# A change to a kernel

A Trainium2 kernel in Tile. Each change is traced through the code before it is run; then its result is given, and at the end why.

## The inputs

From the reference program:

~~~python
D_MODEL = 2048
BATCH = 1
SEQ = 256
DEPTH = 1
GLA_VALUE_WIDTH = D_MODEL // 2
GLA_HEADS = 4
GLA_DV = GLA_VALUE_WIDTH // GLA_HEADS
GLA_DK = GLA_DV // 2
GLA_KEY_WIDTH = GLA_HEADS * GLA_DK
GLA_GATE_RANK = 16
GLA_GATE_NORMALIZER = 16.0
HGRN_WIDTH = D_MODEL // 2
HGRN_EXPAND = 128
HGRN_HEADS = HGRN_WIDTH // HGRN_EXPAND
HGRN_DV = HGRN_WIDTH // HGRN_HEADS
CHUNK = 64
D_FF = 5504
EPS = 1e-6
SPLIT_SIZES = (
    GLA_KEY_WIDTH,
    GLA_KEY_WIDTH,
    GLA_VALUE_WIDTH,
    GLA_VALUE_WIDTH,
    GLA_GATE_RANK,
    HGRN_WIDTH,
    HGRN_WIDTH,
    HGRN_WIDTH,
    HGRN_WIDTH,
    D_MODEL,
    D_MODEL,
)
IN_WIDTH = 2 * GLA_KEY_WIDTH + 2 * GLA_VALUE_WIDTH + GLA_GATE_RANK + 4 * HGRN_WIDTH + 2 * D_MODEL
kernel_name = "hybrid_gla_hgrn2_macaron_sandwich"
_drawn_inputs = setup_inputs
def setup_inputs(seed: int = 0) -> dict:
    key = jax.random.key(seed)
    ks = jax.random.split(key, 24)
    def dense(k, shape, fan_in):
        return jax.random.normal(k, shape, jnp.float32) * (fan_in ** -0.5)
    def gain(k, shape):
        return 1.0 + 0.05 * jax.random.normal(k, shape, jnp.float32)
    return {
        "x": jax.random.normal(ks[0], (BATCH, SEQ, D_MODEL), jnp.float32),
        "ffn1_pre_norm": gain(ks[1], (DEPTH, D_MODEL)),
        "ffn1_w_gate": dense(ks[2], (DEPTH, D_MODEL, D_FF), D_MODEL),
        "ffn1_w_up": dense(ks[3], (DEPTH, D_MODEL, D_FF), D_MODEL),
        "ffn1_w_down": dense(ks[4], (DEPTH, D_FF, D_MODEL), D_FF),
        "ffn1_post_norm": gain(ks[5], (DEPTH, D_MODEL)),
        "mix_pre_norm": gain(ks[6], (DEPTH, D_MODEL)),
        "w_in": dense(ks[7], (DEPTH, D_MODEL, IN_WIDTH), D_MODEL),
        "gla_w_gk_up": dense(ks[8], (DEPTH, GLA_GATE_RANK, GLA_KEY_WIDTH), GLA_GATE_RANK),
        "gla_b_gk": 0.02 * jax.random.normal(ks[9], (DEPTH, GLA_KEY_WIDTH), jnp.float32),
        "gla_norm": gain(ks[10], (DEPTH, GLA_DV)),
        "hgrn_lb_logits": 0.1 * jax.random.normal(ks[11], (DEPTH + 1, HGRN_WIDTH), jnp.float32),
        "hgrn_norm": gain(ks[12], (DEPTH, HGRN_DV)),
        "w_branch_gla": dense(ks[13], (DEPTH, GLA_VALUE_WIDTH, D_MODEL), GLA_VALUE_WIDTH),
        "w_branch_hgrn": dense(ks[14], (DEPTH, HGRN_WIDTH, D_MODEL), HGRN_WIDTH),
        "b_branch_gates": 0.02 * jax.random.normal(ks[15], (DEPTH, 2, D_MODEL), jnp.float32),
        "w_out": dense(ks[16], (DEPTH, D_MODEL, D_MODEL), D_MODEL),
        "mix_post_norm": gain(ks[17], (DEPTH, D_MODEL)),
        "ffn2_pre_norm": gain(ks[18], (DEPTH, D_MODEL)),
        "ffn2_w_gate": dense(ks[19], (DEPTH, D_MODEL, D_FF), D_MODEL),
        "ffn2_w_up": dense(ks[20], (DEPTH, D_MODEL, D_FF), D_MODEL),
        "ffn2_w_down": dense(ks[21], (DEPTH, D_FF, D_MODEL), D_FF),
        "ffn2_post_norm": gain(ks[22], (DEPTH, D_MODEL)),
    }
def setup_inputs(seed=0):
    import zlib
    import numpy as np
    out = dict(_drawn_inputs(seed))
    spreads = {}
    factors = {'gla_b_gk': 8.0, 'hgrn_lb_logits': 8.0, 'b_branch_gates': 8.0, 'ffn2_post_norm': 3.583}
    for name, (base, spread) in spreads.items():
        noise = np.random.default_rng([zlib.crc32(name.encode()), seed]).standard_normal(out[name].shape)
        drawn = base * np.exp(spread * noise) if base else spread * noise
        out[name] = __import__('jax').numpy.asarray(drawn.astype(out[name].dtype))
    for name, factor in factors.items():
        out[name] = (out[name] * factor).astype(out[name].dtype)
    return out
~~~

## The kernel

This version passes the check below. Parts that the changes do not touch are left out, as marked.

~~~python
from contextlib import ExitStack
import concourse.bass as bass
import concourse.tile as tile
from concourse import mybir
from concourse._compat import with_exitstack
F32 = mybir.dt.float32
F32R = mybir.dt.float32r
BF16 = mybir.dt.bfloat16
U8 = mybir.dt.uint8
AF = mybir.ActivationFunctionType
ALU = mybir.AluOpType
AX = mybir.AxisListType
P = 128
D = 2048
NT = 2
KT = D // P
DFF = 5504
FKT = DFF // P
EPS = 1e-6
CB = 512
GATE_NORMALIZER = 16.0
LEVELS = (1, 2, 4, 8, 16, 32, 64)
TAIL = 4
LINE = 256
RW = -(-2 * (16 + CB) * 4 // LINE) * LINE // 4
STEPS = ((3, 2, 2, 2), (6, 2, 2, 2))
RING = 5
AHEAD = 3
SUMS = (1, 3, 4, 6)
O_GQ, O_GK, O_GV, O_GO, O_CODE = 0, 512, 1024, 2048, 3072
O_HQ, O_HF, O_HI, O_HO, O_ZG, O_ZH = 3088, 4112, 5136, 6160, 7184, 9232
class Side:
    def __init__(self):
        self.light, self.heavy, self.due = [], [], False
    def _step(self, queue, g):
        try:
            next(g)
        except StopIteration:
            queue.remove(g)
    def spawn(self, g):
        self.light.append(g)
        self._step(self.light, g)
    def pump(self):
        for g in list(self.light):
            self._step(self.light, g)
        self.due = len(self.heavy) < 2 or not self.due
        if self.due:
            for g in self.heavy[:2]:
                self._step(self.heavy, g)
    def flush(self):
        while self.light:
            for g in list(self.light):
                self._step(self.light, g)
    def until(self, ready):
        while not ready():
            self.pump()
@with_exitstack
def kernel_body(ctx: ExitStack, tc: tile.TileContext, a: dict, out: bass.AP):
    nc = tc.nc
    side = Side()
    const = ctx.enter_context(tc.tile_pool(name="const", bufs=1))
    hpool = ctx.enter_context(tc.tile_pool(name="hpool", bufs=1))
    tpool = ctx.enter_context(tc.tile_pool(name="tpool", bufs=1))
    ring = ctx.enter_context(tc.tile_pool(name="ring", bufs=RING))
    rows = ctx.enter_context(tc.tile_pool(name="rows", bufs=3))
    small = ctx.enter_context(tc.tile_pool(name="small", bufs=4))
    work = ctx.enter_context(tc.tile_pool(name="work", bufs=2))
    psum = ctx.enter_context(tc.tile_pool(name="psum", bufs=8, space=bass.MemoryType.PSUM))
    uid, last = [0], [None]
    def nm(s):
        uid[0] += 1
        return f"{s}_{uid[0]}"
    def ps_tile(s="ps"):
        return psum.tile([P, CB], F32, tag="ps", name=nm(s))
    h = [[hpool.tile([P, CB], F32, name=f"h{t}_{n}") for n in range(4)] for t in range(NT)]
    nhalf = const.tile([P, 4], F32, name="nhalf")
    nc.vector.memset(nhalf, -0.5)
    warm = const.tile([P, 1], F32, name="warm")
    wcol = const.tile([P, KT], F32, name="wcol")
    ident = const.tile([P, P], F32, name="ident")
    nc.scalar.dma_start(ident, a["c_ident"])
    small.tile([P, 32], F32, tag="fill", name="fill", bufs=1)
    def ring_alloc(w):
        hi, lo = [ring.tile([P, RW], F32R, tag=s, name=nm(s))[:, :2 * w]
                  .rearrange("p (i c) -> p i c", i=2) for s in ("whi", "wlo")]
        return [(hi, lo)]
    def wload(src: bass.AP, w: int, apart=False):
        raw = ring.tile([P, RW], F32, tag="raw", name=nm("raw"))[:, :2 * w].rearrange(
            "p (i c) -> p i c", i=2)
        for i in range(2) if apart else [slice(0, 2)]:
            nc.sync.dma_start(raw[:, i, :], src[:, i, :])
        return raw, apart
    def wchunk(src: bass.AP, w: int, alloc=ring_alloc, raw=None):
        raw, apart = raw or wload(src, w)
        parts = alloc(w)
        if len(parts) == 1:
            hi, lo = parts[0]
            for i in range(2) if apart else [slice(0, 2)]:
                split_into(hi[:, i, :], lo[:, i, :], raw[:, i, :])
            return [(hi[:, i, :], lo[:, i, :]) for i in range(2)]
        for i, (hi, lo) in enumerate(parts):
            split_into(hi, lo, raw[:, i, :])
        return parts
    def split_into(hi, lo, src):
        last[0] = nc.scalar.activation(hi, src, AF.Copy)
        nc.vector.tensor_tensor(lo, src, hi.bitcast(F32), op=ALU.subtract)
    def mm3(ps, x, w, start, stop):
        (xhi, xlo), (whi, wlo) = x, w
        nc.tensor.matmul(ps, lhsT=xhi, rhs=whi, start=start, stop=False)
        nc.tensor.matmul(ps, lhsT=xlo, rhs=whi, start=False, stop=False)
        nc.tensor.matmul(ps, lhsT=xhi, rhs=wlo, start=False, stop=stop)
    def gemm_block(w_dram, c0, w, lhs, nkt=KT, held=None, raws=(), ready=()):
        raws, ready = list(raws), list(ready)
        nb = -(-w // CB)
        pss = [[ps_tile(f"mm{t}") for _ in range(nb)] for t in range(NT)]
        def chunk(k0, alloc):
            if ready:
                return ready.pop(0)
            raw = raws.pop(0) if raws else None
            return wchunk(w_dram[k0 * P:(k0 + 2) * P, c0:c0 + w].rearrange("(k p) c -> p k c", p=P),
                          w, alloc, raw)
        def mm(t, k0, parts):
            for i, part in enumerate(parts):
                kt = k0 + i
                x = lhs(t, kt)
                for j, ps in enumerate(pss[t]):
                    sl = slice(j * (w // nb), (j + 1) * (w // nb))
                    mm3(ps[:, :w // nb], x, (part[0][:, sl], part[1][:, sl]),
                        kt == 0, kt == nkt - 1)
# ... lines 130 to 146 left out
    def operand_sums(x, new_part, out):
        yield
        n = len(SUMS)
        groups = [(slice(2 * u0, 2 * u1 + 1, 2 * (u1 - u0)), slice(g, g + 2))
                  for g, (u0, u1) in zip(range(0, n, 2), zip(SUMS[::2], SUMS[1::2]))]
        free = []
        def view():
            if not free:
                t = row_tile("sums")
                free.extend(t[:, i, :n * P].rearrange("p (k c) -> p k c", c=P) for i in range(3))
            return free.pop(0)
        ab = []
        for t in range(NT):
            for i in range(2):
                ab.append(view())
                for k, g in groups:
                    k = slice(k.start + i, k.stop + i, k.step)
                    nc.vector.tensor_tensor(ab[-1][:, g, :], x[0][t][:, k, :].bitcast(F32),
                                            x[1][t][:, k, :].bitcast(F32), op=ALU.add)
                yield
        a11, a12, a21, a22 = ab
        d, s2, s3, s4 = [view() for _ in range(4)]
        nc.vector.tensor_tensor(d, a22, a21, op=ALU.subtract)
        nc.vector.scalar_tensor_tensor(s2, d, -1.0, a11, op0=ALU.mult, op1=ALU.subtract)
        yield
        nc.vector.tensor_tensor(s3, a11, a21, op=ALU.subtract)
        nc.vector.tensor_tensor(s4, a12, s2, op=ALU.add)
        for name, s in (("d", d), ("s2", s2), ("s3", s3), ("s4", s4)):
            yield
            hi, lo = [new_part(i).rearrange("p i c -> p (i c)")[:, :n * P]
                      .rearrange("p (k c) -> p k c", c=P) for i in range(2)]
            split_into(hi, lo, s)
            out[name] = hi, lo
    def gemm_pair(ws, c0, w, lhs, sums, ready):
        c = [[ps_tile(f"c{t}{i}") for i in range(2)] for t in range(NT)]
        p = {}
        begun = set()
        nu = KT // 2
        def part(name, u):
            hi, lo = sums[name]
            i = SUMS.index(u)
            return hi[:, i, :], lo[:, i, :]
        def product(ps, x, wp, key, stop=False):
            mm3(ps[:, :w], x, wp, key not in begun, stop)
            begun.add(key)
        def block(i, kt):
            return ws[i][kt * P:(kt + 1) * P, c0:c0 + w]
        def load(i, k0, c0=c0, w=w):
            return wload(ws[i][k0 * P:(k0 + 2) * P, c0:c0 + w].rearrange("(k p) c -> p k c", p=P), w)
        def split(i, k0, c0=c0, w=w):
            return wchunk(None, w, raw=load(i, k0, c0, w))
        def add(o, x, y, op=ALU.add):
            nc.vector.tensor_tensor(o, x, y, op=op)
        for u in range(nu):
            k0 = 2 * u
            last_sum = u == SUMS[-1]
            if u not in SUMS:
                if u or not ready:
                    ready = [split(0, k0)] + ([split(1, k0)] if u == nu - 1 else [])
                if u == nu - 1:
                    p1, p5, p6, p7 = [p[s][:, :w] for s in ("p1", "p5", "p6", "p7")]
                    t0, t1 = row_tile("psum"), row_tile("psum")
                    r00, ru, r10 = [t0[:, i, :w] for i in range(3)]
                    r01, r11 = [t1[:, i, :w] for i in range(2)]
                    nc.scalar.copy(r00, p1)
                    add(ru, r00, p6)
                    add(r10, ru, p7)
                    add(t1[:, 0:2, :w], t0[:, 1:3, :w],
                        p5.unsqueeze(1).broadcast_to([P, 2, w]))
                for i in range(2):
                    parts = ready.pop(0) if ready else split(i, k0)
                    for t in range(NT):
                        for j in range(2):
                            product(c[t][i], lhs(t, k0 + j), parts[j], (t, i),
                                    u == nu - 1 and j == 1)
                    side.pump()
                continue
            ra, rb = [ring.tile([P, RW], F32, tag="raw", name=nm("raw"))[:, :2 * w]
                      .rearrange("p (i c) -> p i c", i=2) for _ in range(2)]
            wsum, hi, lo = [row_tile(n, d)[:, :, :w] for n, d in
                            (("wsum", F32), ("wsumh", F32R), ("wsuml", F32R))]
            nc.sync.dma_start(ra[:, 0, :], block(0, k0))
            nc.sync.dma_start(ra[:, 1, :], block(1, k0 + 1))
            for i in range(2):
                nc.sync.dma_start(wsum[:, i, :], block(1, k0))
                nc.gpsimd.dma_start(wsum[:, i, :], block(i, k0 + i), accum_op=ALU.add)
            nc.sync.dma_start(rb[:, 1, :], block(0, k0 + 1))
            first = wchunk(None, w, raw=(ra, False))
            add(rb[:, 0, :], wsum[:, 0, :], ra[:, 1, :])
            add(wsum[:, 2, :], rb[:, 0, :], rb[:, 1, :])
            second = wchunk(None, w, raw=(rb, False))
            split_into(hi, lo, wsum)
            third = [(hi[:, i, :], lo[:, i, :]) for i in range(3)]
            if not p:
                for name in ("p1", "p6", "p5", "p7"):
                    p[name] = ps_tile(name)
            product(p["p1"], lhs(0, k0), first[0], "p1", last_sum)
            product(c[0][1], part("s4", u), first[1], (0, 1))
            product(c[0][0], lhs(0, k0 + 1), second[1], (0, 0))
            side.pump()
            product(p["p6"], part("s2", u), second[0], "p6", last_sum)
            product(p["p5"], part("d", u), third[0], "p5", last_sum)
            product(p["p7"], part("s3", u), third[1], "p7", last_sum)
            product(c[1][0], lhs(1, k0 + 1), third[2], (1, 0))
            side.pump()
# ... lines 252 to 254 left out
        for (t, i), x, op in (((0, 0), r00, ALU.add), ((1, 0), r10, ALU.add),
                              ((0, 1), r01, ALU.subtract), ((1, 1), r11, ALU.subtract)):
            add(c[t][i][:, :w], c[t][i][:, :w], x, op)
        return *[[c[t][i] for t in range(NT)] for i in range(2)], ready
    def row_tile(s, dt=F32):
        return rows.tile([P, 3, CB], dt, tag="row", name=nm(s))
    def load_bcast(t, name, n, after):
        with tc.issue_after(after.ins):
            nc.scalar.dma_start(t, a[name][:, n * CB:(n + 1) * CB].broadcast_to([P, CB]))
    def rstd(ss, n, width, tag):
        v = small.tile([P, width], F32, tag=f"{tag}v", name=nm("v"))
        nc.gpsimd.tensor_scalar(v, ss, 1.0 / n, EPS, op0=ALU.mult, op1=ALU.add)
        r = small.tile([P, width], F32, tag=f"{tag}r", name=nm("r"))
        nc.gpsimd.tensor_tensor(r, v, nhalf[:, :width], op=ALU.pow)
        return r
    def transpose4(dst_ps, src, n=4):
        for i in range(n):
            nc.tensor.transpose(dst_ps[:, i * P:(i + 1) * P], src[:, i * P:(i + 1) * P], ident)
    def tiles4(x):
        return x.rearrange("p (k c) -> p k c", c=P)
    def new_xT():
        x = [None] * NT, [None] * NT, [0] * NT
        for t in range(NT):
            alloc_xT(x, t)
        return x
    def alloc_xT(x, t):
        for part, s in zip(x, ("xhi", "xlo")):
            part[t] = tpool.tile([P, KT, P], F32R, tag=f"{s}{t}", name=nm(f"{s}{t}"))
    def lhs_of(x):
        def lhs(t, kt):
            side.until(lambda: x[2][t] > kt)
            return x[0][t][:, kt, :], x[1][t][:, kt, :]
        return lhs
    def to_T(x, t, n, src):
        ps = ps_tile()
        transpose4(ps, src)
        sl = slice(4 * n, 4 * n + 4)
        split_into(x[0][t][:, sl, :], x[1][t][:, sl, :], tiles4(ps))
        x[2][t] = 4 * n + 4
    def rstd4(ss, scale, tag):
        c = 1.0 / (D * scale * scale)
        v = small.tile([P, 4], F32, tag=f"{tag}v", name=nm("v"))
        nc.gpsimd.tensor_tensor(v[:, 0:1], ss[:, 0:1], ss[:, 1:2], op=ALU.add)
        nc.gpsimd.tensor_tensor(v[:, 1:2], v[:, 0:1], ss[:, 2:3], op=ALU.add)
        nc.gpsimd.tensor_scalar(v[:, 2:3], v[:, 1:2], c, EPS / (scale * scale),
                                op0=ALU.mult, op1=ALU.add)
        nc.gpsimd.tensor_scalar(v[:, 3:4], ss[:, 3:4], c, v[:, 2:3], op0=ALU.mult, op1=ALU.add)
        r = small.tile([P, 1], F32, tag=f"{tag}r", name=nm("r"))
        nc.gpsimd.tensor_tensor(r, v[:, 3:4], nhalf[:, :1], op=ALU.pow)
        return r
    def square(src, ss, n):
        sq = work.tile([P, CB], BF16, tag="sq", name=nm("sq"), bufs=1)
        nc.scalar.activation(sq, src, AF.Square, accum_out=ss[:, n:n + 1])
    def first_norm(x, rs, wcol):
        ss = [small.tile([P, 4], F32, tag="ss2", name=nm("ss2")) for _ in range(NT)]
        def piece(t, n):
            ps = ps_tile()
            transpose4(ps, h[t][n])
            for k in range(4 * n, 4 * n + 4):
                hi, lo, src = x[0][t][:, k, :], x[1][t][:, k, :], ps[:, k % 4 * P:(k % 4 + 1) * P]
                w = wcol[:, k:k + 1]
                nc.scalar.activation(hi, src, AF.Copy, scale=w)
                nc.vector.scalar_tensor_tensor(lo, src, w, hi.bitcast(F32),
                                               op0=ALU.mult, op1=ALU.subtract)
            x[2][t] = 4 * n + 4
        def squares(*tns):
            for t, n in tns:
                square(h[t][n], ss[t], n)
# ... lines 323 to 339 left out
    def out_proj(w_dram, nkt, lhs, post, scale, pre, homes, following):
        acc = [[None] * 4 for _ in range(NT)]
        wpost, wpre, free = [], [], []
        nxt, rs, ready = ([None] * NT, [None] * NT, [0] * NT), [None, None], []
        def load(kt, hf, alloc=ring_alloc):
            return wchunk(w_dram[kt * P:(kt + 1) * P, hf * 1024:(hf + 1) * 1024]
                          .rearrange("p (n c) -> p n c", n=2), CB, alloc)
        def mm(t, n, kt, parts):
            if acc[t][n] is None:
                acc[t][n] = ps_tile(f"acc{t}{n}")
            mm3(acc[t][n], lhs(t, kt), parts[n % 2], kt == 0, kt == nkt - 1)
        order = [(kt, hf) for hf in range(2) for kt in range(2)]
        order += [(kt, hf) for kt in range(2, nkt - TAIL) for hf in range(2)]
        for i, (kt, hf) in enumerate(order):
# ... lines 354 to 358 left out
                        t3 = row_tile("row")
# ... lines 360 to 367 left out
        tail = [[(kt, load(kt, hf, homes[hf * TAIL + i]))
                 for i, kt in enumerate(range(nkt - TAIL, nkt))] for hf in range(2)]
        def finish(t, ss):
            r1 = rstd4(ss, scale, "n1")
            def settle(n):
                nc.vector.scalar_tensor_tensor(h[t][n], acc[t][n], r1, h[t][n],
                                               op0=ALU.mult, op1=ALU.add)
            if pre is None:
                for n in range(4):
                    settle(n)
                    eng = nc.sync if n % 2 else nc.scalar
                    eng.dma_start(out[t * P:(t + 1) * P, n * CB:(n + 1) * CB], h[t][n])
                return
            ss2 = small.tile([P, 4], F32, tag="ss2", name=nm("ss2"))
            alloc_xT(nxt, t)
            us = []
            def ahead(n):
                settle(n)
                u = work.tile([P, CB], F32, tag="tmp", name=nm("u"), bufs=3)
                nc.vector.tensor_tensor(u, h[t][n], wpre[n], op=ALU.mult)
                us.append(u)
            ahead(0)
            ahead(1)
            for n, steps in enumerate(STEPS[t]):
                for _ in range(steps):
                    yield
                to_T(nxt, t, n, us[n])
                if n < 2:
                    ahead(n + 2)
                else:
                    for m in (2 * n - 4, 2 * n - 3):
                        square(h[t][m], ss2, m)
            rs[t] = rstd4(ss2, 1.0, f"n2{t}")
        for t in range(NT):
            ss = small.tile([P, 4], F32, tag="ss", name=nm("ss"))
# ... lines 403 to 412 left out
            side.spawn(finish(t, ss))
        return nxt, rs, ready
    def ffn(pre, x, rs, post, pre_next, begin=None, ready=(), following=None):
        with ExitStack() as fctx:
            fwork = fctx.enter_context(tc.tile_pool(name=nm("fwork"), bufs=2, reuse_waits="tile"))
            fpool = fctx.enter_context(tc.tile_pool(name=nm("fpool"), bufs=1, reuse_waits="tile"))
            raws = begin() if begin else ()
            def held(w):
                hi, lo = [fpool.tile([P, 2, w], F32R, tag="hT", name=nm("held"), bufs=11)
                          for _ in range(2)]
                return [(hi, lo)]
            xl = lhs_of(x)
            hT, sums = [], {}
            def new_part(i):
                s = ("hkhi", "hklo")[i]
                return fwork.tile([P, 2, NT * P], F32R, tag=s, name=nm(s), bufs=4)
            def finish(t, f0, w, u, s):
                hn = fwork.tile([P, CB], F32, tag="hn", name=nm("hn"))
                nc.vector.scalar_tensor_tensor(hn[:, :w], u[:, :w], rs[t], s[:, :w],
                                               op0=ALU.mult, op1=ALU.mult)
                yield
                tp = ps_tile()
                transpose4(tp, hn, w // P)
                nc.scalar.activation(hT[f0 // CB][:, :w // P, t * P:(t + 1) * P],
                                     tiles4(tp[:, :w]), AF.Copy)
            for f0 in range(0, DFF, CB):
# ... lines 439 to 447 left out
                for t in range(NT):
                    st = fwork.tile([P, CB], F32, tag="silu", name=nm("silu"))
# ... lines 450 to 454 left out
                hT.append(fpool.tile([P, 4, NT * P], F32, tag="hT", name=nm("hT"), bufs=11))
                for t in range(NT):
                    side.spawn(finish(t, f0, w, u[t], s[t]))
            parts = {}
            def lhs(t, kt):
                g2 = kt // 2
                if g2 not in parts:
                    n = min(2, FKT - g2 * 2)
                    hi, lo = new_part(0), new_part(1)
                    c = g2 % 2 * 2
                    split_into(hi[:, :n, :], lo[:, :n, :], hT[g2 // 2][:, c:c + n, :])
                    parts[g2] = hi, lo
                hi, lo = parts[g2]
                return hi[:, kt % 2, t * P:(t + 1) * P], lo[:, kt % 2, t * P:(t + 1) * P]
            def in_x(i):
                def alloc(w):
                    s = ("xhi1", "xlo1")[i]
                    t = tpool.tile([P, KT, P], F32R, tag=s, name=nm("held"))
                    v = t.rearrange("p k c -> p (k c)").rearrange("p (s i c) -> p s i c", s=2, i=2)
                    return [(v[:, 0], v[:, 1])]
                return alloc
            homes = [in_x(0), in_x(1)] + [ring_alloc] * 2 + [held] * 4
            return out_proj(a[pre + "_w_down"], FKT, lhs, post, 0.5, pre_next, homes, following)
    def mixer(x, rs, ready, following):
        xl = lhs_of(x)
        w_in = a["w_in"]
        with ExitStack() as mctx:
            mp = mctx.enter_context(tc.tile_pool(name="mp", bufs=1, reuse_waits="tile"))
            mp.tile([P, 56], F32, name="mfill")
            b2 = mctx.enter_context(tc.tile_pool(name="b2", bufs=1, reuse_waits="tile"))
            oT, state = {}, {}
            def blk(s, dt=F32):
                return b2.tile([P, CB], dt, tag="b", name=nm(s), bufs=30)
            def held(w):
                return [(blk("held", F32R), blk("held", F32R)) for _ in range(2)]
            q = gemm_block(w_in, O_GQ, CB, xl, held=held, ready=ready)
            diag = mp.tile([P, P], U8, name="diag")
# ... lines 492 to 496 left out
            masks = mp.tile([P, masked, 4, 64], U8, name="masks")
# ... lines 498 to 506 left out
            lb = mp.tile([P, 8], F32, name="lb")
            lc = mp.tile([P, 8], F32, name="lc")
            lm = mp.tile([P, 8], F32, name="lm")
# ... lines 510 to 520 left out
            gnorm = mp.tile([P, 256], F32, name="gnorm")
            nc.scalar.dma_start(gnorm, a["gla_norm"].broadcast_to([P, 256]))
            hnorm = mp.tile([P, P], F32, name="hnorm")
            nc.scalar.dma_start(hnorm, a["hgrn_norm"].broadcast_to([P, P]))
            gk = mp.tile([17, CB], F32, name="gk")
# ... lines 526 to 528 left out
            for t in range(NT):
                r = mp.tile([P, 1], F32, name=f"rq{t}")
                nc.vector.tensor_scalar_mul(r, rs[t], float(P) ** -0.5)
                rq.append(r)
            def transposed(src, dst):
                yield
                tp = ps_tile()
                transpose4(tp, src)
                nc.scalar.copy(dst, tp)
            def scaled(ps, sc, s):
                dst = blk(s)
                nc.scalar.activation(dst, ps, AF.Copy, scale=sc)
                return dst
            def silu(ps, r, sg):
                nc.scalar.activation(sg, ps, AF.Sigmoid, scale=r)
                nc.vector.scalar_tensor_tensor(sg, ps, r, sg, op0=ALU.mult, op1=ALU.mult)
                return sg
            def gate(ps, r, normw, width, s):
                sg = silu(ps, r, blk(s))
                v = sg.rearrange("p (h c) -> p h c", c=width)
                nc.vector.tensor_tensor(
                    v, v, normw.unsqueeze(1).broadcast_to([P, CB // width, width]), op=ALU.mult)
                return sg
            def spawn_T(srcs, s):
                dsts = []
                for src in srcs:
                    dsts.append(blk(s))
                    side.spawn(transposed(src, dsts[-1]))
                return dsts
            def attention(t, qT, kT, fT, vs, gates, dv, br, b0):
# ... lines 559 to 571 left out
                    def halves(x):
                        v = x.rearrange("p (b s c) -> p b s c", s=2, c=c)
                        return v[:, :, 0, :], v[:, :, 1, :]
# ... lines 575 to 621 left out
                for b in range(nb):
# ... lines 623 to 644 left out
                    ss = small.tile([P, hpb], F32, tag="oss", name=nm("oss"))
# ... lines 646 to 662 left out
            def o_lhs(br):
                def lhs(t, kt):
                    hi, lo = oT[br, t, kt // 4]
                    return hi[:, kt % 4, :], lo[:, kt % 4, :]
                return lhs
            def branch_gate(off, row, n):
                bt = blk("bg")
                nc.scalar.dma_start(
                    bt, a["b_branch_gates"][row:row + 1, n * CB:(n + 1) * CB].broadcast_to([P, CB]))
                z = gemm_block(w_in, off + n * CB, CB, xl)
                sz = []
                for t in range(NT):
                    s = blk("sz")
                    nc.vector.scalar_tensor_tensor(s, z[t], rs[t], bt, op0=ALU.mult, op1=ALU.add)
                    nc.scalar.activation(s, s, AF.Sigmoid)
                    sz.append(s)
                return sz
# ... lines 680 to 778 left out
            def merge(t, n, b):
                s, m = szs[n][t], ms[n][t]
                nc.vector.tensor_tensor(s, b, s, op=ALU.mult)
                nc.vector.tensor_tensor(m, m, s, op=ALU.add)
                yield
                to_T(mT, t, n, m)
# ... lines 785 to 792 left out
    wrow = work.tile([P, CB], F32, tag="tmp", name="wrow", bufs=3)[:KT, :P]
    nc.scalar.dma_start(wrow, a["ffn1_pre_norm"][0].rearrange("(k p) -> k p", p=P))
    x, rs = new_xT(), [None, None]
    def begin():
        raws = []
        def load_h(*ns):
            for n in ns:
                for t in range(NT):
                    nc.sync.dma_start(h[t][n], a["x"][t * P:(t + 1) * P, n * CB:(n + 1) * CB])
        def load_w(*cs):
            for c in cs:
                raws.append(wload(a["ffn1_w_gate"][2 * c * P:2 * (c + 1) * P, :CB]
                                  .rearrange("(k p) c -> p k c", p=P), CB, apart=c == 0))
# ... lines 806 to 812 left out
        idle = work.tile([P, CB], F32R, tag="tmp", name="idle", bufs=3)
        nc.gpsimd.memset(idle.bitcast(F32), 0.0)
        ps = ps_tile()
        for _ in range(7):
# ... lines 817 to 822 left out
    def first_of(w_dram, c0):
        def chunk(i):
            return wchunk(w_dram[2 * i * P:2 * (i + 1) * P, c0:c0 + CB]
                          .rearrange("(k p) c -> p k c", p=P), CB)
        return chunk
    x, rs, ready = ffn("ffn1", x, rs, "ffn1_post_norm", "mix_pre_norm", begin,
                       following=first_of(a["w_in"], O_GQ))
    x, rs, ready = mixer(x, rs, ready, first_of(a["ffn2_w_gate"], 0))
    ffn("ffn2", x, rs, "ffn2_post_norm", None, ready=ready)
    side.flush()
_ROWS = ["ffn1_pre_norm", "ffn1_post_norm", "mix_pre_norm", "gla_b_gk", "gla_norm", "hgrn_norm",
         "mix_post_norm", "ffn2_pre_norm", "ffn2_post_norm", "hgrn_lb_logits"]
_MATS = ["x", "ffn1_w_gate", "ffn1_w_up", "ffn1_w_down", "w_in", "gla_w_gk_up", "w_branch_gla",
         "w_branch_hgrn", "b_branch_gates", "w_out", "ffn2_w_gate", "ffn2_w_up", "ffn2_w_down"]
def _constants():
    import numpy as np
    i = np.arange(P)
    masks = []
    for c in [c for c in LEVELS if c < 32]:
        right = i[i % (2 * c) >= c]
        masks.append(np.equal.outer(i // (2 * c), right // (2 * c)) & (i % (2 * c) < c)[:, None])
    return {"c_ident": np.eye(P, dtype=np.float32), "c_masks": np.stack(masks).astype(np.float32)}
def kernel(**inputs):
# ... lines 846 to 858 left out
    for name, v in given.items():
        arrays[f"in_{name}_dram"] = v
        args[name] = nc.dram_tensor(f"in_{name}_dram", v.shape, _mybir.dt.from_np(v.dtype),
                                    kind="ExternalInput").ap()
    shape = tuple(inputs["x"].shape)
    o = nc.dram_tensor("out_0_dram", shape[1:], _mybir.dt.from_np(_np.dtype("float32")),
# ... lines 865 to 870 left out
~~~

## The check

Each version is built for the chip and then run in the instruction-level simulator with its race detector on. The run must end, and the outputs must be finite and agree with the reference within bounds. A version can fail by a data race, a semaphore race, a deadlock, NaN or inf, wrong values, a read of memory that it has not written, or a refusal by the build. The simulator fills memory that was never written with NaN and refuses most reads of bytes that still belong to an earlier tile. Tile gives a tile its slot at its first write; tiles of one tag take their slots in the order in which the code first writes them, while other ready work may be reordered; a deadlock over slots is found when the kernel is built.

## Change 1, to the kernel above

~~~diff
--- before.py
+++ after.py
@@ -26,7 +26,9 @@
 STEPS = ((3, 2, 2, 2), (6, 2, 2, 2))
 RING = 5
 AHEAD = 3
-SUMS = (1, 3, 4, 6)
+SUMS = (2, 4, 6)
+DSUMS = (3, 6, 9, 12, 15)
+DTAIL = 7
 O_GQ, O_GK, O_GV, O_GO, O_CODE = 0, 512, 1024, 2048, 3072
 O_HQ, O_HF, O_HI, O_HO, O_ZG, O_ZH = 3088, 4112, 5136, 6160, 7184, 9232
 class Side:
@@ -144,11 +146,14 @@
                 side.pump()
             side.flush()
         return pss if nb > 1 else [ps[0] for ps in pss]
+    def four_sums(a11, a12, a21, a22, d, s2, s3, s4):
+        nc.vector.tensor_tensor(d, a22, a21, op=ALU.subtract)
+        nc.vector.scalar_tensor_tensor(s2, d, -1.0, a11, op0=ALU.mult, op1=ALU.subtract)
+        nc.vector.tensor_tensor(s3, a11, a21, op=ALU.subtract)
+        nc.vector.tensor_tensor(s4, a12, s2, op=ALU.add)
     def operand_sums(x, new_part, out):
         yield
         n = len(SUMS)
-        groups = [(slice(2 * u0, 2 * u1 + 1, 2 * (u1 - u0)), slice(g, g + 2))
-                  for g, (u0, u1) in zip(range(0, n, 2), zip(SUMS[::2], SUMS[1::2]))]
         free = []
         def view():
             if not free:
@@ -159,103 +164,107 @@
         for t in range(NT):
             for i in range(2):
                 ab.append(view())
-                for k, g in groups:
-                    k = slice(k.start + i, k.stop + i, k.step)
-                    nc.vector.tensor_tensor(ab[-1][:, g, :], x[0][t][:, k, :].bitcast(F32),
-                                            x[1][t][:, k, :].bitcast(F32), op=ALU.add)
+                k = slice(2 * SUMS[0] + i, None, 2 * (SUMS[1] - SUMS[0]))
+                nc.vector.tensor_tensor(ab[-1], x[0][t][:, k, :].bitcast(F32),
+                                        x[1][t][:, k, :].bitcast(F32), op=ALU.add)
                 yield
         a11, a12, a21, a22 = ab
         d, s2, s3, s4 = [view() for _ in range(4)]
-        nc.vector.tensor_tensor(d, a22, a21, op=ALU.subtract)
-        nc.vector.scalar_tensor_tensor(s2, d, -1.0, a11, op0=ALU.mult, op1=ALU.subtract)
-        yield
-        nc.vector.tensor_tensor(s3, a11, a21, op=ALU.subtract)
-        nc.vector.tensor_tensor(s4, a12, s2, op=ALU.add)
+        four_sums(a11, a12, a21, a22, d, s2, s3, s4)
         for name, s in (("d", d), ("s2", s2), ("s3", s3), ("s4", s4)):
             yield
             hi, lo = [new_part(i).rearrange("p i c -> p (i c)")[:, :n * P]
                       .rearrange("p (k c) -> p k c", c=P) for i in range(2)]
             split_into(hi, lo, s)
             out[name] = hi, lo
+    def add(o, x, y, op=ALU.add):
+        nc.vector.tensor_tensor(o, x, y, op=op)
+    class Blocks:
+        def __init__(self, block, w, lhs, part):
+            self.block, self.w, self.lhs, self.part = block, w, lhs, part
+            self.c = [[ps_tile(f"c{t}{i}") for i in range(2)] for t in range(NT)]
+            self.p, self.begun = {}, set()
+        def product(self, key, x, wp, stop=False):
+            ps = self.p[key] if key in self.p else self.c[key[0]][key[1]]
+            mm3(ps[:, :self.w], x, wp, key not in self.begun, stop)
+            self.begun.add(key)
+        def plain(self, kts, t, i, parts, stop=False):
+            for kt, wp in zip(kts, parts):
+                self.product((t, i), self.lhs(t, kt), wp, stop and kt == kts[-1])
+        def seven(self, u, last):
+            w, k0 = self.w, 2 * u
+            ra, rb = [ring.tile([P, RW], F32, tag="raw", name=nm("raw"))[:, :2 * w]
+                      .rearrange("p (i c) -> p i c", i=2) for _ in range(2)]
+            wsum, hi, lo = [row_tile(n, d)[:, :, :w] for n, d in
+                            (("wsum", F32), ("wsumh", F32R), ("wsuml", F32R))]
+            nc.sync.dma_start(ra[:, 0, :], self.block(0, k0))
+            nc.sync.dma_start(ra[:, 1, :], self.block(1, k0 + 1))
+            nc.sync.dma_start(rb[:, 0, :], self.block(1, k0))
+            nc.sync.dma_start(rb[:, 1, :], self.block(0, k0 + 1))
+            first = wchunk(None, w, raw=(ra, False))
+            add(wsum[:, 0:2, :], ra, rb[:, 0:1, :].broadcast_to([P, 2, w]))
+            add(rb[:, 0, :], wsum[:, 0, :], ra[:, 1, :])
+            add(wsum[:, 2, :], rb[:, 0, :], rb[:, 1, :])
+            second = wchunk(None, w, raw=(rb, False))
+            split_into(hi, lo, wsum)
+            third = [(hi[:, i, :], lo[:, i, :]) for i in range(3)]
+            if not self.p:
+                for name in ("p1", "p6", "p5", "p7"):
+                    self.p[name] = ps_tile(name)
+            self.product("p1", self.lhs(0, k0), first[0], last)
+            self.product((0, 1), self.part("s4", u), first[1])
+            self.product((0, 0), self.lhs(0, k0 + 1), second[1])
+            side.pump()
+            self.product("p6", self.part("s2", u), second[0], last)
+            self.product("p5", self.part("d", u), third[0], last)
+            self.product("p7", self.part("s3", u), third[1], last)
+            self.product((1, 0), self.lhs(1, k0 + 1), third[2])
+            side.pump()
+        def share(self):
+            w = self.w
+            p1, p5, p6, p7 = [self.p[s][:, :w] for s in ("p1", "p5", "p6", "p7")]
+            t0, t1 = row_tile("psum"), row_tile("psum")
+            r00, ru, r10 = [t0[:, i, :w] for i in range(3)]
+            nc.scalar.copy(r00, p1)
+            add(ru, r00, p6)
+            add(r10, ru, p7)
+            add(t1[:, 0:2, :w], t0[:, 1:3, :w], p5.unsqueeze(1).broadcast_to([P, 2, w]))
+            self.r = {(0, 0): (r00, ALU.add), (1, 0): (r10, ALU.add),
+                      (0, 1): (t1[:, 0, :w], ALU.subtract), (1, 1): (t1[:, 1, :w], ALU.subtract)}
+        def close(self, t, i):
+            c = self.c[t][i][:, :self.w]
+            add(c, c, *self.r[t, i])
     def gemm_pair(ws, c0, w, lhs, sums, ready):
-        c = [[ps_tile(f"c{t}{i}") for i in range(2)] for t in range(NT)]
-        p = {}
-        begun = set()
         nu = KT // 2
         def part(name, u):
             hi, lo = sums[name]
             i = SUMS.index(u)
             return hi[:, i, :], lo[:, i, :]
-        def product(ps, x, wp, key, stop=False):
-            mm3(ps[:, :w], x, wp, key not in begun, stop)
-            begun.add(key)
-        def block(i, kt):
-            return ws[i][kt * P:(kt + 1) * P, c0:c0 + w]
-        def load(i, k0, c0=c0, w=w):
-            return wload(ws[i][k0 * P:(k0 + 2) * P, c0:c0 + w].rearrange("(k p) c -> p k c", p=P), w)
+        b = Blocks(lambda i, kt: ws[i][kt * P:(kt + 1) * P, c0:c0 + w], w, lhs, part)
         def split(i, k0, c0=c0, w=w):
-            return wchunk(None, w, raw=load(i, k0, c0, w))
-        def add(o, x, y, op=ALU.add):
-            nc.vector.tensor_tensor(o, x, y, op=op)
+            raw = wload(ws[i][k0 * P:(k0 + 2) * P, c0:c0 + w].rearrange("(k p) c -> p k c", p=P), w)
+            return wchunk(None, w, raw=raw)
         for u in range(nu):
             k0 = 2 * u
-            last_sum = u == SUMS[-1]
-            if u not in SUMS:
-                if u or not ready:
-                    ready = [split(0, k0)] + ([split(1, k0)] if u == nu - 1 else [])
-                if u == nu - 1:
-                    p1, p5, p6, p7 = [p[s][:, :w] for s in ("p1", "p5", "p6", "p7")]
-                    t0, t1 = row_tile("psum"), row_tile("psum")
-                    r00, ru, r10 = [t0[:, i, :w] for i in range(3)]
-                    r01, r11 = [t1[:, i, :w] for i in range(2)]
-                    nc.scalar.copy(r00, p1)
-                    add(ru, r00, p6)
-                    add(r10, ru, p7)
-                    add(t1[:, 0:2, :w], t0[:, 1:3, :w],
-                        p5.unsqueeze(1).broadcast_to([P, 2, w]))
-                for i in range(2):
-                    parts = ready.pop(0) if ready else split(i, k0)
-                    for t in range(NT):
-                        for j in range(2):
-                            product(c[t][i], lhs(t, k0 + j), parts[j], (t, i),
-                                    u == nu - 1 and j == 1)
-                    side.pump()
+            if u in SUMS:
+                b.seven(u, u == SUMS[-1])
                 continue
-            ra, rb = [ring.tile([P, RW], F32, tag="raw", name=nm("raw"))[:, :2 * w]
-                      .rearrange("p (i c) -> p i c", i=2) for _ in range(2)]
-            wsum, hi, lo = [row_tile(n, d)[:, :, :w] for n, d in
-                            (("wsum", F32), ("wsumh", F32R), ("wsuml", F32R))]
-            nc.sync.dma_start(ra[:, 0, :], block(0, k0))
-            nc.sync.dma_start(ra[:, 1, :], block(1, k0 + 1))
+            if u or not ready:
+                ready = [split(0, k0)] + ([split(1, k0)] if u == nu - 1 else [])
+            if u == nu - 1:
+                b.share()
             for i in range(2):
-                nc.sync.dma_start(wsum[:, i, :], block(1, k0))
-                nc.gpsimd.dma_start(wsum[:, i, :], block(i, k0 + i), accum_op=ALU.add)
-            nc.sync.dma_start(rb[:, 1, :], block(0, k0 + 1))
-            first = wchunk(None, w, raw=(ra, False))
-            add(rb[:, 0, :], wsum[:, 0, :], ra[:, 1, :])
-            add(wsum[:, 2, :], rb[:, 0, :], rb[:, 1, :])
-            second = wchunk(None, w, raw=(rb, False))
-            split_into(hi, lo, wsum)
-            third = [(hi[:, i, :], lo[:, i, :]) for i in range(3)]
-            if not p:
-                for name in ("p1", "p6", "p5", "p7"):
-                    p[name] = ps_tile(name)
-            product(p["p1"], lhs(0, k0), first[0], "p1", last_sum)
-            product(c[0][1], part("s4", u), first[1], (0, 1))
-            product(c[0][0], lhs(0, k0 + 1), second[1], (0, 0))
-            side.pump()
-            product(p["p6"], part("s2", u), second[0], "p6", last_sum)
-            product(p["p5"], part("d", u), third[0], "p5", last_sum)
-            product(p["p7"], part("s3", u), third[1], "p7", last_sum)
-            product(c[1][0], lhs(1, k0 + 1), third[2], (1, 0))
-            side.pump()
+                parts = ready.pop(0) if ready else split(i, k0)
+                for t in range(NT):
+                    b.plain((k0, k0 + 1), t, i, parts, u == nu - 1)
+                side.pump()
         c1 = c0 + w
         if c1 < DFF:
             ready = [split(i, 0, c1, min(CB, DFF - c1)) for i in range(2)]
-        for (t, i), x, op in (((0, 0), r00, ALU.add), ((1, 0), r10, ALU.add),
-                              ((0, 1), r01, ALU.subtract), ((1, 1), r11, ALU.subtract)):
-            add(c[t][i][:, :w], c[t][i][:, :w], x, op)
-        return *[[c[t][i] for t in range(NT)] for i in range(2)], ready
+        for i in range(2):
+            for t in range(NT):
+                b.close(t, i)
+        return *[[b.c[t][i] for t in range(NT)] for i in range(2)], ready
     def row_tile(s, dt=F32):
         return rows.tile([P, 3, CB], dt, tag="row", name=nm(s))
     def load_bcast(t, name, n, after):
@@ -337,6 +346,37 @@
         squares((0, 3), (1, 3))
         for t in range(NT):
             rs[t] = rstd4(ss[t], 1.0, f"n2{t}")
+    def settled(t, acc, ss, scale, pre, wpre, nxt, rs):
+        r1 = rstd4(ss, scale, "n1")
+        def settle(n):
+            nc.vector.scalar_tensor_tensor(h[t][n], acc[t][n], r1, h[t][n],
+                                           op0=ALU.mult, op1=ALU.add)
+        if pre is None:
+            for n in range(4):
+                settle(n)
+                eng = nc.sync if n % 2 else nc.scalar
+                eng.dma_start(out[t * P:(t + 1) * P, n * CB:(n + 1) * CB], h[t][n])
+            return
+        ss2 = small.tile([P, 4], F32, tag="ss2", name=nm("ss2"))
+        alloc_xT(nxt, t)
+        us = []
+        def ahead(n):
+            settle(n)
+            u = work.tile([P, CB], F32, tag="tmp", name=nm("u"), bufs=3)
+            nc.vector.tensor_tensor(u, h[t][n], wpre[n], op=ALU.mult)
+            us.append(u)
+        ahead(0)
+        ahead(1)
+        for n, steps in enumerate(STEPS[t]):
+            for _ in range(steps):
+                yield
+            to_T(nxt, t, n, us[n])
+            if n < 2:
+                ahead(n + 2)
+            else:
+                for m in (2 * n - 4, 2 * n - 3):
+                    square(h[t][m], ss2, m)
+        rs[t] = rstd4(ss2, 1.0, f"n2{t}")
     def out_proj(w_dram, nkt, lhs, post, scale, pre, homes, following):
         acc = [[None] * 4 for _ in range(NT)]
         wpost, wpre, free = [], [], []
@@ -367,37 +407,6 @@
                 side.flush()
         tail = [[(kt, load(kt, hf, homes[hf * TAIL + i]))
                  for i, kt in enumerate(range(nkt - TAIL, nkt))] for hf in range(2)]
-        def finish(t, ss):
-            r1 = rstd4(ss, scale, "n1")
-            def settle(n):
-                nc.vector.scalar_tensor_tensor(h[t][n], acc[t][n], r1, h[t][n],
-                                               op0=ALU.mult, op1=ALU.add)
-            if pre is None:
-                for n in range(4):
-                    settle(n)
-                    eng = nc.sync if n % 2 else nc.scalar
-                    eng.dma_start(out[t * P:(t + 1) * P, n * CB:(n + 1) * CB], h[t][n])
-                return
-            ss2 = small.tile([P, 4], F32, tag="ss2", name=nm("ss2"))
-            alloc_xT(nxt, t)
-            us = []
-            def ahead(n):
-                settle(n)
-                u = work.tile([P, CB], F32, tag="tmp", name=nm("u"), bufs=3)
-                nc.vector.tensor_tensor(u, h[t][n], wpre[n], op=ALU.mult)
-                us.append(u)
-            ahead(0)
-            ahead(1)
-            for n, steps in enumerate(STEPS[t]):
-                for _ in range(steps):
-                    yield
-                to_T(nxt, t, n, us[n])
-                if n < 2:
-                    ahead(n + 2)
-                else:
-                    for m in (2 * n - 4, 2 * n - 3):
-                        square(h[t][m], ss2, m)
-            rs[t] = rstd4(ss2, 1.0, f"n2{t}")
         for t in range(NT):
             ss = small.tile([P, 4], F32, tag="ss", name=nm("ss"))
             for n in range(4):
@@ -410,7 +419,88 @@
                 if following is not None and t == 0 and n < AHEAD:
                     ready.append(following(n))
                 side.pump()
-            side.spawn(finish(t, ss))
+            side.spawn(settled(t, acc, ss, scale, pre, wpre, nxt, rs))
+        return nxt, rs, ready
+    def down_proj(w_dram, nkt, lhs, sums_of, post, pre, wpost, ys, homes, following):
+        acc = [[None] * 4 for _ in range(NT)]
+        wpre, free = [], []
+        nxt, rs, ready = ([None] * NT, [None] * NT, [0] * NT), [None, None], []
+        ss = [small.tile([P, 4], F32, tag="ss", name=nm("ss")) for _ in range(NT)]
+        parts = {}
+        def part(name, u):
+            hi, lo = parts[u]
+            i = ("d", "s2", "s3", "s4").index(name)
+            return hi[:, i, :], lo[:, i, :]
+        def split(hf, kt, alloc=ring_alloc):
+            return wchunk(w_dram[kt * P:(kt + 1) * P, hf * 1024:(hf + 1) * 1024]
+                          .rearrange("p (n c) -> p n c", n=2), CB, alloc)
+        def weigh(t, n):
+            square(acc[t][n], ss[t], n)
+            o = acc[t][n]
+            if n < 2:
+                o = ys()
+            nc.vector.tensor_tensor(o, acc[t][n], wpost[n], op=ALU.mult)
+            acc[t][n] = o
+        ahead = []
+        for hf in range(2):
+            lhs_h = lhs()
+            b = Blocks(lambda i, kt: w_dram[kt * P:(kt + 1) * P,
+                                            (2 * hf + i) * CB:(2 * hf + i + 1) * CB],
+                       CB, lhs_h, part)
+            n = nkt - DTAIL if hf else nkt
+            kt = 0
+            while kt < n:
+                u = kt // 2
+                if not hf and u + 1 in DSUMS:
+                    parts[u + 1] = sums_of(u + 1)
+                if u in DSUMS:
+                    b.seven(u, u == DSUMS[-1])
+                    kt += 2
+                    continue
+                chunk = ahead.pop(0) if ahead else split(hf, kt)
+                if kt == 2 * DSUMS[-1] + 2:
+                    ahead = [split(hf, kt + 1)]
+                    b.share()
+                if not hf and kt in (8, 9, 10, 11):
+                    load_bcast(wpost[kt - 8], post, kt - 8, last[0])
+                if hf and pre is not None and kt in (32, 33, 34, 35):
+                    if not free:
+                        t3 = row_tile("row")
+                        free += [t3[:, j, :] for j in range(3)]
+                    wpre.append(free.pop(0))
+                    load_bcast(wpre[-1], pre, kt - 32, last[0])
+                for t in range(NT):
+                    for i in range(2):
+                        b.plain((kt,), t, i, chunk[i:i + 1], kt == nkt - 1)
+                if not hf and kt == 1:
+                    side.flush()
+                kt += 1
+            if not hf:
+                ahead = [split(1, kt) for kt in range(2)]
+                for t in range(NT):
+                    for i in range(2):
+                        b.close(t, i)
+                        acc[t][i] = b.c[t][i]
+                        weigh(t, i)
+        tail = [(kt, split(1, kt, homes[i])) for i, kt in enumerate(range(nkt - DTAIL, nkt))]
+        for key in ((0, 1), (1, 0), (1, 1)):
+            b.close(*key)
+        for t in range(NT):
+            for n in (2, 3):
+                for i, (kt, chunk) in enumerate(tail):
+                    b.plain((kt,), t, n - 2, chunk[n - 2:n - 1], kt == nkt - 1)
+                    if i % 2:
+                        side.pump()
+                    if following is not None and t == 0 and i == 3 * (n - 2):
+                        ready.append(following(len(ready)))
+                if (t, n) == (0, 2):
+                    b.close(0, 0)
+                acc[t][n] = b.c[t][n - 2]
+                weigh(t, n)
+                if following is not None and (t, n) == (0, 2):
+                    ready.append(following(len(ready)))
+                side.pump()
+            side.spawn(settled(t, acc, ss[t], 0.5, pre, wpre, nxt, rs))
         return nxt, rs, ready
     def ffn(pre, x, rs, post, pre_next, begin=None, ready=(), following=None):
         with ExitStack() as fctx:
@@ -455,26 +545,44 @@
                 hT.append(fpool.tile([P, 4, NT * P], F32, tag="hT", name=nm("hT"), bufs=11))
                 for t in range(NT):
                     side.spawn(finish(t, f0, w, u[t], s[t]))
-            parts = {}
-            def lhs(t, kt):
-                g2 = kt // 2
-                if g2 not in parts:
-                    n = min(2, FKT - g2 * 2)
-                    hi, lo = new_part(0), new_part(1)
-                    c = g2 % 2 * 2
-                    split_into(hi[:, :n, :], lo[:, :n, :], hT[g2 // 2][:, c:c + n, :])
-                    parts[g2] = hi, lo
-                hi, lo = parts[g2]
-                return hi[:, kt % 2, t * P:(t + 1) * P], lo[:, kt % 2, t * P:(t + 1) * P]
-            def in_x(i):
-                def alloc(w):
-                    s = ("xhi1", "xlo1")[i]
-                    t = tpool.tile([P, KT, P], F32R, tag=s, name=nm("held"))
-                    v = t.rearrange("p k c -> p (k c)").rearrange("p (s i c) -> p s i c", s=2, i=2)
-                    return [(v[:, 0], v[:, 1])]
-                return alloc
-            homes = [in_x(0), in_x(1)] + [ring_alloc] * 2 + [held] * 4
-            return out_proj(a[pre + "_w_down"], FKT, lhs, post, 0.5, pre_next, homes, following)
+            def lhs():
+                parts = {}
+                def get(t, kt):
+                    g2 = kt // 2
+                    if g2 not in parts:
+                        n = min(2, FKT - g2 * 2)
+                        hi, lo = new_part(0), new_part(1)
+                        c = g2 % 2 * 2
+                        split_into(hi[:, :n, :], lo[:, :n, :], hT[g2 // 2][:, c:c + n, :])
+                        parts[g2] = hi, lo
+                    hi, lo = parts[g2]
+                    return hi[:, kt % 2, t * P:(t + 1) * P], lo[:, kt % 2, t * P:(t + 1) * P]
+                return get
+            def in_x(s, dt):
+                return tpool.tile([P, 4, CB], dt, tag=s, name=nm("held"))
+            wpost = in_x("xlo1", F32)
+            places = []
+            def sums_of(u):
+                if not places:
+                    v = in_x(("xhi0", "xlo0", "xhi1")[DSUMS.index(u) // 2], F32R)
+                    places.extend((v[:, j, :], v[:, j + 1, :]) for j in (0, 2))
+                v = hT[u // 2][:, u % 2 * 2:u % 2 * 2 + 2, :]
+                s = work.tile([P, CB], F32, tag="tmp", name=nm("sums"), bufs=3)
+                sv = tiles4(s)
+                four_sums(v[:, 0, :P], v[:, 1, :P], v[:, 0, P:], v[:, 1, P:],
+                          *[sv[:, i, :] for i in range(4)])
+                hi, lo = [tiles4(x) for x in places.pop(0)]
+                split_into(hi, lo, sv)
+                return hi, lo
+            def held_x(w):
+                v = in_x("xhi1", F32R)
+                return [(v[:, 0:2, :], v[:, 2:4, :])]
+            ytags = ["hn", "hn", "silu", "silu"]
+            def ys():
+                return fwork.tile([P, CB], F32, tag=ytags.pop(), name=nm("y"))
+            return down_proj(a[pre + "_w_down"], FKT, lhs, sums_of, post, pre_next,
+                             [wpost[:, n, :] for n in range(4)], ys,
+                             [held_x] + [ring_alloc] * 2 + [held] * 4, following)
     def mixer(x, rs, ready, following):
         xl = lhs_of(x)
         w_in = a["w_in"]
~~~

### Trace

1. Hunks in order.
 - Constants: `SUMS` becomes (2, 4, 6); `DSUMS` = (3, 6, 9, 12, 15) and `DTAIL` = 7 are new.
 - `four_sums` is factored out. `operand_sums` uses one strided slice and three k-tiles per view.
 - `gemm_pair` becomes the class `Blocks` (`product`, `plain`, `seven`, `share`, `close`). It touches tags "raw", "whi", "wlo", "row" and "ps". The two accumulating DMAs become one plain load into `rb[:, 0, :]` and a vector add.
 - `settled` is lifted out of `out_proj`.
 - `down_proj` is new: two halves of four column groups, the seven-product form at five u values, and a tail of 7 k-tiles.
 - `ffn`: `lhs()` returns a fresh getter, and `in_x` tiles take tags xhi0, xlo0, xhi1 and xlo1. `sums_of`, `held_x` and `ys` are new.

2. Does the slice in `operand_sums` pick the right tiles? `slice(2 * SUMS[0] + i, None, 2 * (SUMS[1] - SUMS[0]))` gives 4, 8, 12 for i = 0 and 5, 9, 13 for i = 1, out of 16. These are 2u and 2u+1 for u = 2, 4, 6, and the view holds n*P = 384 columns as 3 by 128. Eight views need three "row" tiles of three pieces, which matches bufs=3. The index holds.

3. Are the weight sums in `seven` the old ones? Before, `wsum[:, i, :]` was block(1,k0) plus block(i,k0+i). Now `ra` holds block(0,k0) and block(1,k0+1), and `rb[:, 0, :]` holds block(1,k0). The line `add(wsum[:, 0:2, :], ra, rb[:, 0:1, :].broadcast_to([P, 2, w]))` yields the same two sums. `add(rb[:, 0, :], wsum[:, 0, :], ra[:, 1, :])` then overwrites rb[0] after its last read as block(1,k0), on the same engine under Tile's tracking. All operands are SBUF, and the values are unchanged.

4. Loop bounds in `down_proj`, with nkt = 43. In half 0, n = 43. In half 1, n = 36 and the tail is kt 36 to 42. At kt 32, `b.share()` runs after u = 15 has closed the p products. The single-tile steps visit each kt once, and `seven` advances kt by 2.

5. PSUM. Half 0 writes four c tiles, then four p tiles at u = 3, so all 8 banks are held. After `share` at kt 32 the p banks come free and half 1's c tiles take them. Half 0's c tiles are released by `weigh`, which writes to `ys()`; the tag list silu, silu, hn, hn fits two buffers each. Half 1's p tiles then follow. The PSUM plan fits, and it also means that half 1 cannot write a c tile before half 0's u = 15 products are finished.

6. Closing before the tail: `b.close(*key)` adds r into c on VectorE, then tail matmuls without start add to it. The Trainium skill's PSUM page says a VectorE write leaves the written bits alone, and a matmul without `first_mm` adds where the bit is set. Earlier matmuls set those bits over all CB columns, so the sum is right.

7. Which tiles hold the operand sums? `sums_of` refills `places` only when it is empty, with one [P, 4, CB] tile giving two places. The tag is `("xhi0", "xlo0", "xhi1")[DSUMS.index(u) // 2]`. Five calls give xhi0 for u = 3 and 6, xlo0 for 9 and 12, and xhi1 for 15. `tpool` has bufs=1, so each tag has one slot. The layout assumes exactly one call per u.

8. Is there exactly one call per u? The guard is `if not hf and u + 1 in DSUMS:` with `u = kt // 2`, and outside `seven` the step is `kt += 1`. By hand:
 - kt 0 to 3: u = 0, 0, 1, 1; u + 1 is 1 or 2, so no call.
 - kt 4: u = 2, u + 1 = 3. First `sums_of(3)` call: the xhi0 tile X is made, and place 0 is popped.
 - kt 5: u = 2 again, u + 1 = 3. Second call: place 1 is popped and `parts[3]` is replaced by it. `places` is now empty.
 - kt 6: u = 3 runs `seven` and reads `parts[3]`, which is the second half of X. kt becomes 8.
 - kt 8, 9: u = 4, no call.
 - kt 10: u = 5, u + 1 = 6. `places` is empty, index(6) // 2 = 0, so `in_x("xhi0", F32R)` makes a second tile Y on the one xhi0 slot.
 Nothing tests for kt even or for `u + 1` already in `parts`, so the double call is certain.

9. Can Y get its slot? Y needs X released, and X is released after its last accessor. `parts` is declared outside the `hf` loop, and half 1 calls no `sums_of`. At half 1, kt 6, `b.seven(3, ...)` reads `part("s4", 3)`, s2, d and s3 from X. So the first write of Y, the `split_into` of kt 10, waits for half 1's u = 3 matmuls.

10. Could those matmuls be scheduled ahead of Y? They need half 1's p tiles (tag "ps"), and `product((0, 1), ...)` needs half 1's c tile. Tiles of one tag are first written in code order. By step 5 no bank frees for half 1 until `share` has read half 0's p1, p5, p6 and p7. Half 0's p group includes the u = 6 products, which read `parts[6]` from Y. The chain closes: Y's write → release of X → half 1 u = 3 → PSUM banks → half 0 `share` → half 0 u = 6 → Y's write. Reordering other work does not cut it.

11. The same pattern repeats for u = 9 and 12 on xlo0: kt 16 and 17 use both places, then kt 22 asks for xlo0 again while `parts[9]` is still wanted in half 1. At u = 15 both calls fit in one xhi1 tile.

12. Remaining places. `four_sums(v[:, 0, :P], v[:, 1, :P], v[:, 0, P:], v[:, 1, P:], ...)` passes a11, a12, a21, a22 in the order `operand_sums` uses. `held` takes 8 of 11 hT slots after kt 35, and hT[0] to hT[7] are last read at kt 31, so it fits. The fourth wpre row waits for a row slot held by `share` until closes that do not depend on it, so it adds no cycle. The tail's four g2 parts fit hkhi/hklo bufs=4. ffn's gate loop is partly left out, but it does not bear on step 8.

13. Weighing: the arithmetic and PSUM use look sound. The repeated `sums_of` call makes a second xhi0 tile while the first is needed by the second half. This is certain on every schedule and comes up while slots are allocated in the build, before any value is computed. The forecast is a slot deadlock in ffn1's down projection.

Verdict before the run: it deadlocks (chance of passing: 3 in 100).

### Result

The version deadlocked.

~~~text
DeadlockException: Deadlock detected!
Tile held_898_4320 (needed by I-4326, InstActivation from kernel.py::107) is waiting for a slot of tag 'xhi0' of pool 'tpool' (bufs=1); all of that tag's slots are held by held_864_4172.
Tile whi_937_4503 (needed by I-4505, InstActivation from kernel.py::107) is waiting for a slot of tag 'whi' of pool 'ring' (bufs=5); all of that tag's slots are held by whi_914_4386, whi_916_4393, whi_921_4426, whi_926_4448, whi_931_4474.
Tile hkhi_963_4620 (needed by I-4622, InstActivation from kernel.py::107) is waiting for a slot of tag 'hkhi' of pool 'fwork_5' (bufs=4); all of that tag's slots are held by hkhi_923_4430, hkhi_933_4478, hkhi_948_4541, hkhi_953_4572.
Tile raw_960_4614 (needed by I-4615, InstDMACopy from kernel.py::93) is waiting for a slot of tag 'raw' of pool 'ring' (bufs=5); all of that tag's slots are held by raw_936_4501, raw_939_4519, raw_940_4520, raw_950_4566, raw_955_4588.
Tile wsumh_942_4522 (needed by I-4539, InstActivation from kernel.py::107) is waiting for a slot of tag 'row' of pool 'rows' (bufs=3); all of that tag's slots are held by wsum_941_4521, wsumh_912_4380, wsuml_913_4381.
Tile sums_965_4636 (needed by I-4637, InstTensorTensor from kernel.py::150) is waiting for a slot of tag 'tmp' of pool 'work' (bufs=3); all of that tag's slots are held by sums_899_4321, sums_905_4351, sums_959_4607.
Tile held_958_4606 (needed by I-4612, InstActivation from kernel.py::107) is waiting for a slot of tag 'xlo0' of pool 'tpool' (bufs=1); all of that tag's slots are held by held_928_4464.
If the tiles on a line above must be live at the same time, raise bufs= for their tag or give some of them another tag.
  line 974, in kernel: with _tile.TileContext(nc) as tc:
~~~

## Trying a fix

Step 8 found this fault, and steps 9 to 11 its cycle. `held_898` is the second xhi0 tile, `held_864` the first; `held_958` waiting on `held_928` is the xlo0 twin. The repair makes one call per u, so the guard tests `parts` too.

~~~diff
--- before.py
+++ after.py
@@ -452,5 +452,5 @@
             while kt < n:
                 u = kt // 2
-                if not hf and u + 1 in DSUMS:
+                if not hf and u + 1 in DSUMS and u + 1 not in parts:
                     parts[u + 1] = sums_of(u + 1)
                 if u in DSUMS:
~~~

Five calls now take five places: two each in xhi0 and xlo0, one in xhi1, so neither xhi0 nor xlo0 is requested again before half 1's last `seven`. The other waits hung on those two. What the deadlock hid is the risk: the second wpre row tile needs `share`'s slot, the tail takes 8 of the 11 hT slots, and three closes add into open accumulation groups. By count all fit, so a pass is likelier than not. Chance of passing: 77 in 100.

The patched version stopped with an error in the simulator.

~~~text
RuntimeError: Attempt to read from psum tensor c01_1065_5074 but that data is in the middle of an accumulation group. 
~~~

### A second try, on top of the first

The first try's cause was right: the slot deadlock is gone, and a fault that it hid now shows. The message names a read of `c01_1065_5074`, the c tile of t = 0, i = 1. Its number lies above those of the half 0 tiles in the earlier message, so it is likely ffn1's half 1 tile. There `b.plain` passes `kt == nkt - 1` as stop, true only at kt 42. `for key in ((0, 1), (1, 0), (1, 1)):` closes three tiles after kt 35, with seven k-tiles still to add, and (0, 1) is read first. Step 6 weighed only the written bits. Each read must follow its group's stop, as `b.close(0, 0)` does. Closing every tile after its own tail supplies that without reopening a stopped group. Half 0, `gemm_pair` and `share` already read after the stop.

~~~diff
--- before.py
+++ after.py
@@ -484,6 +484,4 @@
                         weigh(t, i)
         tail = [(kt, split(1, kt, homes[i])) for i, kt in enumerate(range(nkt - DTAIL, nkt))]
-        for key in ((0, 1), (1, 0), (1, 1)):
-            b.close(*key)
         for t in range(NT):
             for n in (2, 3):
@@ -494,6 +492,5 @@
                     if following is not None and t == 0 and i == 3 * (n - 2):
                         ready.append(following(len(ready)))
-                if (t, n) == (0, 2):
-                    b.close(0, 0)
+                b.close(t, n - 2)
                 acc[t][n] = b.c[t][n - 2]
                 weigh(t, n)
~~~

Each half 1 c tile is now read once, after its kt 42 stop and before `weigh`; the sum has the same terms. The new risk is the row tag: `share`'s two tiles live until the t = 1 closes, so the second wpre tile waits for them. Those closes need only tail operands already placed and no wpre row, so no cycle appears. Values and later stages remain unproved, which leaves a moderate doubt. Chance of passing: 83 in 100.

The patched version passed the check.

The pass confirms that one `sums_of` call per u ends the slot cycle and that reads after the stop satisfy the check; the patched version was not run on a chip. The first edit removes the slot deadlock. The second meets the simulator's rule on open groups and mends no fault that a chip is shown to have. The change's five sums, seven-product form and tail of 7 stay. Given up is the placing of three of half 1's closes before their own tail matmuls. Of the two `share` row tiles, the first is now held until the close of (1, 0) and the second until the close of (1, 1).

## Why change 1 failed

One rule decides the first fault: at bufs=1 a tile kept for a second pass blocks any later tile of its tag, and where the second pass waits for the first, as here for its PSUM banks, the first pass must not need that later tile. The slot count comes from the code and the first message. Before the change the down projection kept no operand sums, and its `in_x` tiles held tail weights only, on xhi1 and xlo1.

The second fault has its own rule. The simulator refuses a read of one of these PSUM tiles between its group's first matmul and the one with stop, whatever the written bits say. The Trainium skill's PSUM page says that the hardware allows a synchronised read of a partial sum inside a group, so the early closes met the simulator's stricter rule. Before the change every printed close came after the stop: `gemm_pair` set it at `u == nu - 1 and j == 1` and added the shared terms afterwards.

On a chip. The build stops while the instructions are being ordered, so no program exists and nothing reaches a chip.

The trace in hindsight. The forecast was right, and by the real cause. Step 8 decided it, steps 9 and 10 closed the cycle through half 1's banks, and step 11's xlo0 prediction matches the message. Recounted: strided tiles 4, 8, 12 and 5, 9, 13; double calls at kt 4/5, 10/11, 16/17, 22/23 and 28/29; 8 of 11 hT slots; four part pairs in the tail. "ffn1" also holds: four names from `new_xT` precede fwork_5. Step 6 argued the early closes from the written bits and did not weigh the simulator's rule on open groups, which the first try's run then met. Step 13's remark that the PSUM use looked sound was therefore false for the check. Step 12's slot counts for hT and for the tail's parts fit the pass. Its remark on the wpre row was made for the early closes; in the patched version that row waits for later ones, and the run still ended.

To carry over. When a loop counter changes from pairs to single tiles, count how often a guard on `kt // 2` fires, and follow any allocator with state through the repeated calls. Where the second pass waits for the first, as here for its PSUM banks, a tile kept for the second pass must not share a bufs=1 tag with one that the first pass still has to write. Check also that each read of a PSUM tile comes after its group's stop: written bits that make the sum right do not make the simulator accept the read.
